# A change to a kernel

A Trainium2 kernel in raw Bass. Each change is traced through the code before it is run; then its result is given, and at the end why.

## The inputs

From the reference program:

~~~python
D_MODEL = 1024
BATCH = 1
SEQ = 256
DEPTH = 1
DEC_BATCH = 8
DEC_SEQ = 1
PAST_LEN = 2048
PAGE_SIZE = 128
MIX_W = D_MODEL
CONV_W = MIX_W // 2
CONV_GROUPS = 4
CONV_K = 3
RET_W = MIX_W // 2
RET_HEADS = 4
RET_HD = RET_W // RET_HEADS
RET_CHUNK = 128
ROPE_BASE = 10000.0
PROJ_W = 3 * CONV_W + 4 * RET_W
N_EXPERTS = 32
TOP_K = 4
D_FF = D_MODEL
SWIGLU_LIMIT = 7.0
SWIGLU_ALPHA = 1.702
EXPERT_BLOCK = 128
RMS_EPS = 1e-6
GN_EPS = 1e-5
kernel_name = "hymba_conv_retention_moe_step"
_drawn_inputs = setup_inputs
def setup_inputs(seed: int = 0) -> dict:
    key = jax.random.key(seed)
    ks = jax.random.split(key, 20)
    f32 = jnp.float32
    nrm = lambda k, s, sc: jax.random.normal(k, s, f32) * sc
    return {
        "x_prompt": nrm(ks[0], (BATCH, SEQ, D_MODEL), 1.0),
        "x_sample": nrm(ks[1], (DEC_BATCH, DEC_SEQ, D_MODEL), 1.0),
        "state_conv": nrm(ks[2], (DEPTH, DEC_BATCH, CONV_K - 1, CONV_W), 1.0),
        "state_ret": nrm(ks[3], (DEPTH, DEC_BATCH, RET_HEADS, RET_HD, RET_HD), 0.5),
        "norm_mix": 1.0 + nrm(ks[4], (DEPTH, D_MODEL), 0.02),
        "w_in": nrm(ks[5], (DEPTH, D_MODEL, PROJ_W), D_MODEL ** -0.5),
        "conv_w": nrm(ks[6], (DEPTH, CONV_K, CONV_W), CONV_K ** -0.5),
        "ret_norm": 1.0 + nrm(ks[7], (DEPTH, RET_W), 0.02),
        "w_out": nrm(ks[8], (DEPTH, MIX_W, D_MODEL), MIX_W ** -0.5),
        "norm_ffn": 1.0 + nrm(ks[9], (DEPTH, D_MODEL), 0.02),
        "w_router": nrm(ks[10], (DEPTH, D_MODEL, N_EXPERTS), D_MODEL ** -0.5),
        "b_router": nrm(ks[11], (DEPTH, N_EXPERTS), 0.01),
        "w_up": nrm(ks[12], (DEPTH, N_EXPERTS, D_MODEL, 2 * D_FF), D_MODEL ** -0.5),
        "b_up": nrm(ks[13], (DEPTH, N_EXPERTS, 2 * D_FF), 0.01),
        "w_down": nrm(ks[14], (DEPTH, N_EXPERTS, D_FF, D_MODEL), D_FF ** -0.5),
        "b_down": nrm(ks[15], (DEPTH, N_EXPERTS, D_MODEL), 0.01),
        "norm_final": 1.0 + nrm(ks[16], (D_MODEL,), 0.02),
    }
def setup_inputs(seed=0):
    import zlib
    import numpy as np
    out = dict(_drawn_inputs(seed))
    spreads = {}
    factors = {'ret_norm': 4.154, 'b_router': 2.799, 'b_up': 8.0, 'b_down': 22.117, 'norm_final': 8.176}
    for name, (base, spread) in spreads.items():
        noise = np.random.default_rng([zlib.crc32(name.encode()), seed]).standard_normal(out[name].shape)
        drawn = base * np.exp(spread * noise) if base else spread * noise
        out[name] = __import__('jax').numpy.asarray(drawn.astype(out[name].dtype))
    for name, factor in factors.items():
        out[name] = (out[name] * factor).astype(out[name].dtype)
    return out
~~~

## The kernel

This version passes the check below. Parts that the changes do not touch are left out, as marked.

~~~python
from contextlib import ExitStack
import concourse.bass as bass
from concourse import mybir
F32 = mybir.dt.float32
BF16 = mybir.dt.bfloat16
I32 = mybir.dt.int32
U32 = mybir.dt.uint32
ALU = mybir.AluOpType
ACT = mybir.ActivationFunctionType
AX = mybir.AxisListType
P = 128
D = 1024
SEQ = 256
NS = 8
T = SEQ + NS
CT = 3
CONV_W = 512
HEADS = 4
HD = 128
CHUNK = 128
PROJ = 7 * 512
E = 32
TOP = 4
FF = 1024
KT = D // P
CAP = 64
# ... lines 27 to 29 left out
RMS_EPS = 1e-6
GN_EPS = 1e-5
W = 256
UC = 4
DC = 2
CPR = UC + DC
FIRST = CPR
RING = 9
TOK = [(0, 128), (128, 128), (256, NS)]
XC, GB, GC, Q, K, V, G = range(7)
ORDER = [K, Q, V, GC, XC, G, GB]
def hybrid_layer(nc, x_prompt, x_sample, state_conv, state_ret, norm_mix, w_in, conv_w, ret_norm, w_out,
# ... lines 42 to 47 left out
    with ExitStack() as top:
        def make(ctx):
            def sb(name, shape, dt=F32):
                return ctx.enter_context(nc.sbuf_tensor(name, shape, dt))
            return sb
        def sem(name):
            return top.enter_context(nc.semaphore(name))
        sb = make(top)
        ring_a = sb("ring_a", [P, FIRST, 4 * FF])
        ring_b = sb("ring_b", [P, RING - FIRST, 4 * FF])
        ident = sb("ident", [P, P])
        slots = sb("slots", [P, P])
        minus_half = sb("minus_half", [P, 1])
        x_tok = sb("x_tok", [P, CT, D])
        h_tok = sb("h_tok", [P, CT, D])
        vec = sb("vec", [P, 104])
        pick = sb("pick", [P, CT, CAP])
        pick_b = sb("pick_b", [P, CT, CAP], BF16)
        xn_s = sb("xn_s", [P, D], BF16)
        rankm = sb("rankm", [P, CT, E])
        gates = sb("gates", [P, CT, E])
        bias_up = sb("bias_up", [P, E, 2, KT])
        counts = sb("counts", [P, E], I32)
        most = sb("most", [P, 1], I32)
        bank = top.enter_context(nc.psum_tensor("bank", [P, 8, 512], F32))
# ... lines 73 to 76 left out
        landed = [sem(f"landed{s}") for s in range(RING)]
        slots_in = sem("slots_in")
        pick_ready = sem("pick_ready")
        out_done = sem("out_done")
        stream = [("u", 0, j) for j in range(UC)]
# ... lines 82 to 85 left out
        def chunk_src(chunk):
            kind, e, j = chunk
            return w_up_v[e, j] if kind == "u" else w_down_v[e, j]
        def last_src(p, c):
            return w_down[0, E - 1, c * 4 * P:(c + 1) * 4 * P, p * 512:(p + 1) * 512].rearrange("(p k) n -> p k n", k=4)
        with ExitStack() as ph:
            sb = make(ph)
            carved = [0, 0]
            def carve(pair, *shape):
                size = int(np.prod(shape))
                view = ring_b[:, pair, carved[pair]:carved[pair] + size]
                carved[pair] += size
                if len(shape) == 2:
# ... lines 99 to 123 stand in the diff
            sample32 = h_tok[0:HEADS * NS, 0, 0:3 * HD].rearrange("p (a d) -> p a d", a=3)
            k_part = h_tok[:, 1, 0:32]
            q_part = h_tok[:, 1, 32:64]
            v_part = h_tok[:, 1, 64:64 + HD]
            o_part = h_tok[:, 1, 192:192 + HD]
            scores = h_tok[:, 2, :].rearrange("p (c h n) -> p c h n", c=2, h=HEADS)
            q_xi = h_tok[:, 0, 512:1024].rearrange("p (h n) -> p h n", h=HEADS)
# ... lines 131 to 140 stand in the diff
            ident_in = sem("ident_in")
            rows_in = sem("rows_in")
            misc_in = sem("misc_in")
            state_in = sem("state_in")
            win = [sem(f"win{s}") for s in range(2)]
            v_chain = sem("v_chain")
            a_chain = sem("a_chain")
            g_chain = sem("g_chain")
# ... lines 149 to 154 left out
            proj_psum = sem("proj_psum")
# ... lines 156 to 174 left out
            mean_psum = sem("mean_psum")
            dev_ready = sem("dev_ready")
            var_psum = sem("var_psum")
            std_ready = sem("std_ready")
            mix_ready = sem("mix_ready")
# ... lines 180 to 189 stand in the diff
            exp_ready = sem("exp_ready")
            mask_ready = sem("mask_ready")
            rank_psum = sem("rank_psum")
            bu_in = sem("bu_in")
            bu_psum = sem("bu_psum")
            bu_ready = sem("bu_ready")
            x_zero = sem("x_zero")
            xn_zero = sem("xn_zero")
            xn_ready = sem("xn_ready")
            xc_used = sem("xc_used")
# ... lines 200 to 212 stand in the diff
            idxf = rt[:, 228:228 + CT * TOP].rearrange("p (c k) -> p c k", c=CT)
            gsum = rt[:, 252:252 + CT]
            mask = rt[:, 256:256 + CT * E].rearrange("p (c e) -> p c e", c=CT)
            ONEH = CT * TOP * E
            onehot = qr[:, :, :].rearrange("p h n -> p (h n)")[:, 0:ONEH].rearrange("p (c k e) -> p c k e", c=CT, k=TOP)
# ... lines 218 to 234 stand in the diff
                sp.wait_ge(snew, 1)
                sp.dma_start(ret_sample[0].rearrange("b h (x d) e -> (b h x) d e", x=4), state).then_inc(state_out, 16)
                sp.wait_ge(ncv_rows, 1)
                sp.dma_start(conv_prompt[0, 0], nc_rows[0:2, :]).then_inc(out_done, 16)
                sp.dma_start(conv_sample[0, :, 1, :], nc_rows[2:2 + NS, :]).then_inc(out_done, 16)
            @block.sync
            def _(sp):
                sp.dma_start(x_tok[:, 0, :], x_prompt[0, 0:P]).then_inc(x_in[0], 16)
                sp.dma_start(ident[:], c_square[:, 0, :]).then_inc(ident_in, 16)
                sp.dma_start(x_tok[:, 1, :], x_prompt[0, P:SEQ]).then_inc(x_in[1], 16)
                sp.wait_ge(x_zero, 1)
                sp.dma_start(x_tok[0:NS, 2, :], x_sample.rearrange("b s d -> (b s) d")).then_inc(x_in[2], 16)
                sp.dma_start(rows[0:8, :], norm_mix.rearrange("a (k p) -> (a k) p", p=P)).then_inc(rows_in, 16)
                sp.dma_start(rows[8:12, :], ret_norm.rearrange("a (k p) -> (a k) p", p=P)).then_inc(rows_in, 16)
                sp.dma_start(rows[12:24, :], conv_w[0].rearrange("j (m p) -> (j m) p", p=P)).then_inc(rows_in, 16)
                sp.dma_start(rows[24:88, :], state_conv[0].rearrange("b j (m p) -> (b j m) p", p=P)).then_inc(rows_in, 16)
                sp.dma_start(rows[88:96, :], norm_ffn.rearrange("a (k p) -> (a k) p", p=P)).then_inc(rows_in, 16)
                sp.dma_start(g_pairs, norm_ffn[0].rearrange("(c n) -> c n", c=4)).then_inc(rows_in, 16)
                sp.dma_start(square[:], c_square[:, 1:8, :]).then_inc(const_in, 16)
                sp.dma_start(rope[:], c_rope).then_inc(const_in, 16)
                sp.dma_start(xi[:], c_xi[:, 0:HEADS, :]).then_inc(const_in, 16)
                sp.dma_start(zeta[:], c_xi[:, HEADS, 0:HEADS]).then_inc(const_in, 16)
                sp.dma_start(route[:], c_route).then_inc(const_in, 16)
                for j in range(2):
                    sp.dma_start(w_ring[:, j], mix_src(j)).then_inc(win[j], 16)
                sp.dma_start(slots[:], c_slots).then_inc(slots_in, 16)
                sp.dma_start(state, state_ret[0].rearrange("b h (x d) e -> (b h x) d e", x=4)).then_inc(state_in, 16)
                sp.dma_start(w_rt[:], w_router[0].rearrange("(k p) e -> p k e", p=P)).then_inc(misc_in, 16)
                sp.dma_start(b_rt[:], b_router.partition_broadcast(P)[:, 0, :]).then_inc(misc_in, 16)
# ... lines 264 to 274 stand in the diff
                            sp.wait_ge(bu_psum, 1)
                        elif j == 13:
                            sp.wait_ge(summed, 5)
                        elif j == 15:
                            store_states(sp)
                        if j % 2 and k < 5:
                            sp.dma_start(ring_a[:, k, :], chunk_src(stream[k])).then_inc(landed[k], 16)
# ... lines 282 to 287 stand in the diff
                pool.memset(x_tok[:, 2, :], 0.0).then_inc(x_zero, 1)
                pool.memset(minus_half[:], -0.5).then_inc(g_chain, 1)
                pool.memset(xn_s[:], 0.0).then_inc(xn_zero, 1)
                chain = [1]
                def root(out, in_, eps, n):
                    chain[0] += 1
                    pool.tensor_scalar(out, in_, eps, None, ALU.add).then_inc(g_chain, 1)
                    pool.wait_ge(g_chain, chain[0])
                    return pool.tensor_tensor(out, out, minus_half[0:n].broadcast_to(list(out.shape)), ALU.pow)
                def scale(summed, at):
                    for c, (t0, n) in enumerate(TOK):
# ... lines 299 to 309 stand in the diff
                    return pe.transpose(out, in_, ident[0:n, 0:n])
                pe.wait_ge(ident_in, 16)
                for k in range(KT):
                    for c, (t0, n) in enumerate(TOK):
                        if k == 0:
                            pe.wait_ge(x_scaled, c + 1)
                        if k == 0 and c == 1:
                            pe.wait_ge(rows_in, 16 * 6)
                            turn(bank[:, 7, 0:96], rows[0:96, :], 96)
                            for pair in range(2):
                                mm = turn(bank[:, 7, 96 + 4 * pair:100 + 4 * pair], g_pairs[:, pair:2 * P - 1 + pair:2], 4)
# ... lines 321 to 325 left out
                def project(j):
                    for m in range(4):
                        i = 4 * j + m
                        slot = i // 2 % 2
# ... lines 330 to 349 left out
                for j in range(2 * FF // P):
                    at = j // 4 * 4 * P + j % 4
# ... lines 352 to 371 left out
                for c in range(2):
                    for h in range(HEADS):
                        at = slice(c * CHUNK, (c + 1) * CHUNK)
# ... lines 375 to 404 left out
                for h in range(HEADS):
                    pe.matmul(bank[:, 4 + h, 0:T], square[:, MEAN, :], tmp[:, h, :],
                              start=True, stop=True).then_inc(mean_psum, 1)
                next(last)
                for h in range(HEADS):
                    pe.wait_ge(dev_ready, h + 1)
                    pe.matmul(bank[:, 4 + h, 0:T], square[:, MEAN, :], vt[:, h, :],
                              start=True, stop=True).then_inc(var_psum, 1)
                next(last)
                pe.wait_ge(std_ready, 1)
                for m in range(4):
                    mm = turn(bank[0:2 + NS, 4, m * P:(m + 1) * P], nc_t[:, m, :], P)
                mm.then_inc(ncv_psum, 1)
# ... lines 418 to 473 stand in the diff
                chain = [0]
                def link(ins):
                    chain[0] += 1
                    ins.then_inc(a_chain, 1)
                    act.wait_ge(a_chain, chain[0])
                for c, (t0, n) in enumerate(TOK):
# ... lines 480 to 482 left out
                    nc.scalar.activation(junk[0:n], x_tok[0:n, c, :].rearrange("p (a b) -> p a b", a=4), ACT.Square,
                                         scale=D ** -0.5, accum_out=small[0:n, c:c + 1]).then_inc(ssq_done, 1)
# ... lines 485 to 487 left out
                nc.scalar.activation(vec[:, 0:96], bank[:, 7, 0:96], ACT.Copy).then_inc(vec_ready, 1)
                act.wait_ge(vec_ready, 1)
                for k in range(KT):
                    act.wait_ge(xnt_psum, k + 1)
                    nc.scalar.activation(xnt[:, k, :], bank[:, k, 0:T], ACT.Copy,
                                         scale=vec[:, k:k + 1]).then_inc(xnt_ready, 1)
# ... lines 494 to 510 left out
                for b, dst in ((0, k_tok), (1, k_tok), (2, v_tok), (3, v_tok)):
                    act.wait_ge(kv_tok_psum, b + 1)
                    for h in range(HEADS):
                        ins = nc.scalar.activation(dst[:, b % 2, h, :], bank[:, 4 + b, h * HD:(h + 1) * HD], ACT.Copy,
                                                   scale=zeta[:, h:h + 1] if b < 2 else 1.0)
# ... lines 516 to 518 left out
                for c in range(2):
                    act.wait_ge(o_psum, c + 1)
                    nc.scalar.activation(tmp[:, :, c * P:(c + 1) * P],
                                         bank[:, 4 + c, :].rearrange("p (h n) -> p h n", h=HEADS),
                                         ACT.Copy).then_inc(o_ready, 1)
                for m in range(4):
                    act.wait_ge(proj_psum, 4 * 5 + m + 1)
                    nc.scalar.activation(sg[:, m, :], bank[:, m, 0:T], ACT.Silu).then_inc(proj_out, 1)
                act.wait_ge(eps_ready, 1)
                for h in range(HEADS):
                    act.wait_ge(var_psum, h + 1)
                    nc.scalar.activation(vt[:, h, :], bank[:, 4 + h, 0:T], ACT.Sqrt,
# ... lines 531 to 568 stand in the diff
                chain = [0]
                def link(ins):
                    chain[0] += 1
                    ins.then_inc(v_chain, 1)
                    dve.wait_ge(v_chain, chain[0])
                tt, ts, stt = nc.vector.tensor_tensor, nc.vector.tensor_scalar, nc.vector.scalar_tensor_tensor
                nc.vector.memset(small[:, 14:15], GN_EPS).then_inc(eps_ready, 1)
                nc.vector.memset(small[:, 6:12], 0.0).then_inc(small_zero, 1)
                for c, (t0, n) in enumerate(TOK):
                    dve.wait_ge(scale_ready, c + 1)
                    ts(h_tok[0:n, c, :], x_tok[0:n, c, :], small[0:n, 3 + c:4 + c], None, ALU.mult).then_inc(x_scaled, 1)
# ... lines 580 to 582 left out
                for k in range(KT):
                    ins = ts(w_rt[:, k, :], w_rt[:, k, :], vec[:, 88 + k:89 + k], None, ALU.mult)
# ... lines 585 to 642 left out
                for h in range(HEADS):
                    ins = stt(out=state1[:, h, :], in0=state1[:, h, :], scalar=float(gammas[h][1]),
# ... lines 645 to 671 left out
                def gate_conv(m):
                    dve.wait_ge(proj_psum, 24 + m + 1)
                    tt(mix_in[:, m, :], mix_in[:, m, :], bank[:, m, 0:T], ALU.mult).then_inc(gated, 1)
                for h in range(HEADS):
                    dve.wait_ge(mean_psum, h + 1)
                    link(tt(tmp[:, h, :], tmp[:, h, :], bank[:, 4 + h, 0:T], ALU.subtract))
                    tt(vt[:, h, :], tmp[:, h, :], tmp[:, h, :], ALU.mult).then_inc(dev_ready, 1)
                gate_conv(0)
                dve.wait_ge(dev_ready, HEADS)
                link(tt(tmp[:, :, :], tmp[:, :, :], sg[:, :, :], ALU.mult))
                gate_conv(1)
                for h in range(HEADS):
                    dve.wait_ge(std_ready, h + 1)
                    link(nc.vector.reciprocal(vt[:, h, :], vt[:, h, :]))
                    tt(mix_in[:, 4 + h, :], tmp[:, h, :], vt[:, h, :], ALU.mult).then_inc(mix_ready, 1)
                    if h == 2:
# ... lines 688 to 738 stand in the diff
                link(nc.vector.tensor_reduce(gates[:], prod.rearrange("p c k e -> p c e k"), AX.X, ALU.add))
        with ExitStack() as ph:
            sb = make(ph)
            xg = sb("xg", [P, 512])
            xs = sb("xs", [P, 2, KT, CAP])
            h_rows = sb("h_rows", [P, FF])
            hb = sb("hb", [P, 2, KT, CAP])
            sig = sb("sig", [P, KT, CAP])
            av = sb("av", [P, KT, CAP])
# ... lines 748 to 752 left out
            b_down_sb = g_fin[0:E, :]
# ... lines 754 to 784 left out
            bd_in = sem("bd_in")
# ... lines 786 to 799 left out
            H, Y, X, HT, C = 0, 2, 3, 4, 6
            YL, CL = (Y, H), (C, HT)
            SUMS = CT * (E + 2)
            LAST = E * CPR
# ... lines 804 to 814 left out
            def each_overflow(eng, greatest, body, at_round=None, after=None):
                k = eng.alloc_register(f"rounds_{eng.engine.name}")
                eng.reg_mov(k, 0)
                with eng.If(greatest > CAP):
                    with eng.Fori(1, OVER) as r:
                        if at_round is not None:
                            at_round(r)
                        with eng.Fori(0, E) as e:
                            count = eng.value_load(counts[0:1, bass.ds(e, 1)], min_val=0, max_val=T)
                            with eng.If(count > r * CAP):
                                body(e, eng.snap(k, min_val=0, max_val=E * OVER))
                                eng.reg_add(k, k, 1)
                    if after is not None:
                        after(eng.snap(k, min_val=0, max_val=E * OVER))
# ... lines 829 to 835 stand in the diff
                        for c in range(2):
                            sp.dma_start(ring(s)[:, c * 2 * FF:(c + 1) * 2 * FF].rearrange("p (k n) -> p k n", k=4),
                                         last_src(s - LAST + 2, c)).then_inc(landed[s % RING] if c == 0 else last_in[s - LAST + 2], 16)
                        continue
                    if s == RING - 1:
# ... lines 841 to 848 stand in the diff
                def overflow(e, k):
                    sp.wait_ge(mm_done, k * CPR + LAST)
                    for j in range(CPR):
                        sp.dma_start(ring(j), w_up_v[e, j] if j < UC else w_down_v[e, j - UC]).then_inc(landed[j], 16)
                each_overflow(sp, greatest_load(sp), overflow)
                for c in range(2):
                    sp.wait_ge(fin_ready, c + 1)
                    sp.wait_ge(fin_rows, c + 1)
                    sp.dma_start(y_prompt[0, c * P:(c + 1) * P, :], h_tok[:, c, :]).then_inc(stored, 16)
                sp.wait_ge(fin_ready, 3)
                sp.wait_ge(fin_rows, 3)
                sp.dma_start(y_sample.rearrange("b s d -> (b s) d"), h_tok[0:NS, 2, :]).then_inc(stored, 16)
# ... lines 861 to 878 left out
            def _(pe):
# ... lines 880 to 899 left out
                def turn_x(n):
                    pe.wait_ge(xg_copied, n + 1)
                    for j in range(4):
                        at = j // 2 * 2 * P + j % 2
# ... lines 904 to 938 left out
                def combine(n, c):
                    t0, m = TOK[c]
# ... lines 941 to 958 left out
                    for half in range(2):
                        at = slice(half * CAP, (half + 1) * CAP)
# ... lines 961 to 969 left out
                def combine_last(p, c):
                    t0, m = TOK[c]
# ... lines 972 to 976 left out
                    for half in range(2):
                        at = slice(half * CAP, (half + 1) * CAP)
# ... lines 979 to 981 left out
                def bias(c):
                    t0, m = TOK[c]
# ... lines 984 to 1083 left out
            def _(act):
# ... lines 1085 to 1117 left out
                def square_part(p, c, done):
                    n = TOK[c][1]
                    nc.scalar.activation(sig[0:n].rearrange("p j s -> p (j s)"), h_tok[0:n, c, p * 512:(p + 1) * 512],
                                         ACT.Square, scale=D ** -0.5,
                                         accum_out=st[0:n, 3 * p + c:3 * p + c + 1]).then_inc(done, 1)
# ... lines 1123 to 1332 left out
    xi = np.zeros((P, HEADS + 1, CHUNK), f)
# ... lines 1334 to 1337 left out
    half = HD // 2
    inv = (f(10000.0) ** (-np.arange(half, dtype=f) / f(half))).astype(f)
    at = np.concatenate([np.arange(SEQ), np.full(NS, 2048)]).astype(f)
# ... lines 1341 to 1345 left out
    route = np.zeros((P, E + CT + 33), f)
# ... lines 1347 to 1351 left out
    slots = np.tile(np.arange(P, dtype=f) % CAP, (P, 1))
# ... lines 1353 to 1358 left out
def build(nc, inputs):
# ... lines 1360 to 1362 left out
    for name, a in [(n, inputs[n]) for n in _INS] + list(consts.items()):
        a = np.ascontiguousarray(a)
        arrays[f"in_{name}"] = a
        args.append(nc.dram_tensor(f"in_{name}", a.shape, mybir.dt.from_np(a.dtype), kind="ExternalInput").ap())
# ... lines 1367 to 1376 left out
~~~

## The check

Each version is built for the chip and then run in the instruction-level simulator with its race detector on. The run must end, and the outputs must be finite and agree with the reference within bounds. A version can fail by a data race, a semaphore race, a deadlock, NaN or inf, wrong values, a read of memory that it has not written, or a refusal by the build. The simulator fills memory that was never written with NaN and refuses most reads of bytes that still belong to an earlier tile.

## Change 1, to the kernel above

~~~diff
--- before.py
+++ after.py
@@ -99,25 +99,26 @@
                     return view.rearrange("p (a b) -> p a b", a=shape[0])
                 return view.rearrange("p (a b c) -> p a b c", a=shape[0], b=shape[1])
             w_ring = ring_b[:, 2, :].rearrange("p (s k w) -> p s k w", s=2, k=KT)
-            xnt = carve(0, KT, T)
             kr = carve(0, HEADS, T)
             rope = carve(0, 2, T)
-            w_rt = carve(0, KT, E)
+            packed = carve(0, 3, NS * HEADS)
+            carved[0] = 2 * FF
+            k_tok = carve(0, 2, HEADS, HD)
+            v_tok = carve(0, 2, HEADS, HD)
             mix_in = carve(1, KT, T)
-            v_tok = carve(1, 2, HEADS, HD)
-            square = carve(1, 7, P)
+            tmp = carve(1, HEADS, T)
+            xi = carve(1, HEADS, CHUNK)
+            w_rt = sb("w_rt", [P, KT, E])
+            xnt = sb("xnt", [P, KT, T])
+            square = sb("square", [P, 7, P])
             qr = sb("qr", [P, HEADS, T])
             vt = sb("vt", [P, HEADS, T])
             sg = sb("sg", [P, HEADS, T])
-            tmp = sb("tmp", [P, HEADS, T])
-            xi = sb("xi", [P, HEADS, CHUNK])
             zeta = sb("zeta", [P, HEADS])
             route = sb("route", [P, E + CT + 33])
             rows = sb("rows", [P, P])
             u_pad = sb("u_pad", [P, HEADS, SEQ + 2])
-            packed = sb("packed", [P, 3, NS * HEADS])
             u_s = sb("u_s", [P, HEADS, NS])
-            k_tok = sb("k_tok", [P, 2, HEADS, HD])
             small = sb("small", [P, 16])
             state = ring_a[:, 5, :].rearrange("p (d e) -> p d e", e=HD)
             outer = ring_a[:, 4, :].rearrange("p (d e) -> p d e", e=HD)
@@ -131,10 +132,13 @@
             state1 = h_tok[:, 1, 512:1024].rearrange("p (h n) -> p h n", h=HEADS)
             g_pairs = k_tok[0:4, 0, 0:2, :].rearrange("p h e -> p (h e)")
             nc_t = sb("nc_t", [P, HEADS, 2 + NS])
-            nc_rows = v_tok[0:2 + NS, 0, :, :].rearrange("p h e -> p (h e)")
+            nc_rows = u_pad[:].rearrange("p h n -> p (h n)")[0:2 + NS, 0:CONV_W]
             b_rt = sb("b_rt", [P, E])
             UPPER, MEAN, ONES, DECAY = 0, 1, 2, 3
-            TOKEN_BANK = ((2, 3, 4), (5, 6, 4))
+            HT0, MISC, LOGIT, RANK = 5, 7, 64, 160
+            COUNT = RANK + CT * E
+            wo_slot = [ring_b[:, pair, at:at + 2 * FF].rearrange("p (k w) -> p k w", k=4)
+                       for pair in (0, 2) for at in (0, 2 * FF)]
             decay = square[:, DECAY:DECAY + HEADS, :]
             x_in = [sem(f"x_in{c}") for c in range(CT)]
             const_in = sem("const_in")
@@ -180,10 +184,17 @@
             ncv_ready = sem("ncv_ready")
             ncv_psum = sem("ncv_psum")
             ncv_rows = sem("ncv_rows")
+            wo_in = [sem(f"wo_in{i}") for i in range(4)]
             wo_psum = sem("wo_psum")
-            wo_out = sem("wo_out")
+            ws_psum = sem("ws_psum")
+            hs_copied = sem("hs_copied")
+            hs_in = sem("hs_in")
+            h0_ready = sem("h0_ready")
+            h1_ready = sem("h1_ready")
+            h2_ready = sem("h2_ready")
+            ht_act = sem("ht_act")
+            ht_dve = sem("ht_dve")
             ht_psum1 = sem("ht_psum1")
-            h_ready = sem("h_ready")
             ssq2 = sem("ssq2")
             lg_psum = sem("lg_psum")
             top_ready = sem("top_ready")
@@ -200,13 +211,11 @@
             gated = sem("gated")
             w_rt_ready = sem("w_rt_ready")
             small_zero = sem("small_zero")
-            logits_read = sem("logits_read")
-            lg_copied = sem("lg_copied")
             scale_ready = sem("scale_ready")
             eps_ready = sem("eps_ready")
             state1_out = sem("state1_out")
             state_out = sem("state_out")
-            rt = kr[:, :, :].rearrange("p h n -> p (h n)")
+            rt = qr[:, :, :].rearrange("p h n -> p (h n)")[:, CT * TOP * E:]
             logit = rt[:, 0:CT * E].rearrange("p (c e) -> p c e", c=CT)
             top8 = rt[:, 96:96 + CT * 8].rearrange("p (c e) -> p c e", c=CT)
             gate = rt[:, 216:216 + CT * TOP].rearrange("p (c k) -> p c k", c=CT)
@@ -218,17 +227,22 @@
             prod = vt[:, :, :].rearrange("p h n -> p (h n)")[:, 0:ONEH].rearrange("p (c k e) -> p c k e", c=CT, k=TOP)
             idx8 = sb("idx8", [P, CT, 8], U32)
             b_up_sb = ring_a[0:E, 3, 0:2 * FF]
-            lg_rows = sg[0:E, 0, :]
             junk = u_pad[:, :, 0:256]
+            sg_flat = sg[:].rearrange("p h n -> p (h n)")
+            hs_part = sg_flat[:, 0:2 * P]
+            junk2 = sg_flat[:, 512:1024]
+            h_t = [xnt[:].rearrange("p k t -> p (k t)")[:, c * D:(c + 1) * D].rearrange("p (k t) -> p k t", k=KT)
+                   for c in range(2)]
+            h_t.append(vt[:].rearrange("p h n -> p (h n)")[:, 512:512 + KT * NS].rearrange("p (k t) -> p k t", k=KT))
             block = ph.enter_context(nc.Block())
             w_in_v = w_in[0].rearrange("(k p) n -> p k n", p=P)
-            w_out_v = w_out[0].rearrange("(k p) n -> p k n", p=P)
             def mix_src(j):
-                if j < 2 * len(ORDER):
-                    at = ORDER[j // 2] * 512 + j % 2 * W
-                    return w_in_v[:, :, at:at + W]
-                j -= 2 * len(ORDER)
-                return w_out_v[:, :, j * W:(j + 1) * W]
+                at = ORDER[j // 2] * 512 + j % 2 * W
+                return w_in_v[:, :, at:at + W]
+            def out_src(i):
+                n, late = i // 2, i % 2
+                rows = slice(0, 4 * P) if late else slice(4 * P, 8 * P)
+                return w_out[0, rows, n * 512:(n + 1) * 512].rearrange("(k p) w -> p k w", p=P)
             def store_states(sp):
                 sp.wait_ge(s2_ready, 1)
                 sp.dma_start(ret_prompt[0, 0].rearrange("h d e -> d h e"), state1).then_inc(state1_out, 16)
@@ -264,11 +278,14 @@
                 sp.dma_start(b_up_sb, b_up[0]).then_inc(bu_in, 16)
                 sp.dma_start(conv_sample[0, :, 0, :], state_conv[0, :, 1, :]).then_inc(out_done, 16)
                 for j in range(2, 2 * len(ORDER) + 4):
-                    if j < 2 * len(ORDER) + 2:
+                    if j < 2 * len(ORDER):
                         sp.wait_ge(proj_psum, 2 * (j - 1))
+                        sp.dma_start(w_ring[:, j % 2], mix_src(j)).then_inc(win[j % 2], 16)
                     else:
-                        sp.wait_ge(wo_psum, 2 * (j - 2 * len(ORDER) - 1))
-                    sp.dma_start(w_ring[:, j % 2], mix_src(j)).then_inc(win[j % 2], 16)
+                        i = j - 2 * len(ORDER)
+                        if i >= 2:
+                            sp.wait_ge(proj_psum, 2 * (2 * len(ORDER) - 3 + i))
+                        sp.dma_start(wo_slot[i], out_src(i)).then_inc(wo_in[i], 16)
                     if j >= 5:
                         k = (j - 5) // 2
                         if j == 11:
@@ -282,6 +299,13 @@
                         elif j == 16:
                             sp.wait_ge(state_out, 16)
                             sp.dma_start(ring_a[:, 5, :], chunk_src(stream[5])).then_inc(landed[5], 16)
+                sp.wait_ge(hs_copied, 8)
+                for g in range(4):
+                    sp.dma_start(h_tok[0:NS, 2, :].rearrange("p (n g t) -> p g n t", n=2, g=4)[:, g],
+                                 hs_part[32 * g:32 * g + NS, :].rearrange("p (n t) -> p n t", n=2)).then_inc(hs_in, 16)
+                sp.wait_ge(wo_psum, 4)
+                for s in range(FIRST, RING - 1):
+                    sp.dma_start(ring_b[:, s - FIRST, :], chunk_src(stream[s])).then_inc(landed[s], 16)
                 sp.wait_ge(state1_out, 16)
             @block.gpsimd
             def _(pool):
@@ -299,11 +323,14 @@
                         pool.wait_ge(summed, c + 1)
                         root(small[0:n, at + 3 + c:at + 4 + c], small[0:n, at + c:at + c + 1], RMS_EPS, n).then_inc(scale_ready, 1)
                 scale(ssq_done, 0)
-                pool.wait_ge(ssq2, 2 * CT)
-                chain[0] += 1
-                pool.tensor_tensor(small[:, 9:12], small[:, 6:9], small[:, 9:12], ALU.add).then_inc(g_chain, 1)
-                pool.wait_ge(g_chain, chain[0])
-                root(small[:, 9:12], small[:, 9:12], RMS_EPS, P).then_inc(scale_ready, 1)
+                for i, c in enumerate((0, 2, 1)):
+                    n = TOK[c][1]
+                    pool.wait_ge(ssq2, 2 * i + 2)
+                    chain[0] += 1
+                    pool.tensor_tensor(small[0:n, 9 + c:10 + c], small[0:n, 6 + c:7 + c], small[0:n, 9 + c:10 + c],
+                                       ALU.add).then_inc(g_chain, 1)
+                    pool.wait_ge(g_chain, chain[0])
+                    root(small[0:n, 9 + c:10 + c], small[0:n, 9 + c:10 + c], RMS_EPS, n).then_inc(scale_ready, 1)
             @block.tensor
             def _(pe):
                 def turn(out, in_, n):
@@ -418,56 +445,83 @@
                 next(last)
                 pe.wait_ge(std_ready, 4)
                 pe.wait_ge(ncv_rows, 1)
-                def by_token(m):
-                    pe.wait_ge(wo_out, m + 1)
-                    if m == 4:
-                        pe.wait_ge(h_ready, 3)
-                        pe.wait_ge(ssq2, 3)
-                    for c, (t0, n) in enumerate(TOK):
-                        turn(bank[0:n, TOKEN_BANK[m // 4][c], (m % 4) * P:(m % 4 + 1) * P], xnt[:, m, t0:t0 + n],
-                             P).then_inc(ht_psum1, 1)
-                    if m == 0:
-                        pe.wait_ge(w_rt_ready, 1)
-                    pe.matmul(bank[0:E, 7, 0:T], w_rt[:, m, :], xnt[:, m, :], start=(m == 0),
-                              stop=(m == KT - 1)).then_inc(lg_psum, 1)
-                for m in range(KT):
-                    slot = m // 2 % 2
-                    if m % 2 == 0:
-                        pe.wait_ge(win[slot], 16 * (len(ORDER) + m // 4 + 1))
-                    if m < 2:
-                        pe.wait_ge(gated, 3 + m)
-                    else:
-                        pe.wait_ge(wo_out, m - 1)
-                    for k in (4, 5, 6, 7, 0, 1, 2, 3):
-                        for c, (t0, n) in enumerate(TOK) if k == 0 else ():
-                            pe.matmul(bank[:, m % 2, t0:t0 + n], x_tok[0:n, c, m * P:(m + 1) * P], ident[0:n, 0:n],
-                                      start=False, stop=False)
-                        if m == 0:
-                            if k >= 4:
-                                pe.wait_ge(mix_ready, k - 3)
-                            else:
-                                pe.wait_ge(gated, k + 1)
-                        mm = pe.matmul(bank[:, m % 2, 0:T], w_ring[:, slot, k, m % 2 * P:(m % 2 + 1) * P],
-                                       mix_in[:, k, :], start=(k == 4), stop=(k == 3))
-                    mm.then_inc(wo_psum, 1)
-                    if m:
-                        by_token(m - 1)
-                by_token(KT - 1)
-                pe.wait_ge(lg_copied, 1)
-                for c, (t0, n) in enumerate(TOK):
-                    mm = turn(bank[0:n, 0, c * E:(c + 1) * E], lg_rows[:, t0:t0 + n], E)
-                mm.then_inc(lg_psum, 1)
-                pe.wait_ge(logits_read, 1)
+                def out_rows(c, i):
+                    n, late = i // 2, i % 2
+                    if c == 0:
+                        pe.wait_ge(wo_in[i], 16)
+                    for a in range(4):
+                        if c == 0 and n == 0:
+                            pe.wait_ge(gated, a + 1) if late else pe.wait_ge(mix_ready, a + 1)
+                        k = a if late else 4 + a
+                        mm = pe.matmul(bank[:, 2 * c + n, :], mix_in[:, k, c * P:(c + 1) * P], wo_slot[i][:, a, :],
+                                       start=(late == 0 and a == 0), stop=(late == 1 and a == 3))
+                    if late:
+                        mm.then_inc(wo_psum, 1)
+                def out_samples(i):
+                    n, late = i // 2, i % 2
+                    for a in range(4):
+                        k = a if late else 4 + a
+                        for g in range(4):
+                            mm = pe.matmul(bank[32 * g:32 * g + NS, 4, n * P:(n + 1) * P], mix_in[:, k, SEQ:T],
+                                           wo_slot[i][:, a, g * P:(g + 1) * P],
+                                           start=(late == 0 and a == 0), stop=(late == 1 and a == 3))
+                    if late:
+                        mm.then_inc(ws_psum, 1)
+                def turn_rows(c, n):
+                    for a in range(4):
+                        at = slice((4 * n + a) * P, (4 * n + a + 1) * P)
+                        mm = turn(bank[:, HT0 + n, a * P:(a + 1) * P], h_tok[:, c, at], P)
+                    mm.then_inc(ht_psum1, 1)
+                def logits(c, ks):
+                    n = TOK[c][1]
+                    for k in ks:
+                        mm = pe.matmul(bank[0:n, MISC, LOGIT + c * E:LOGIT + (c + 1) * E], h_t[c][:, k, 0:n],
+                                       w_rt[:, k, :], start=(k == 0), stop=(k == KT - 1))
+                    return mm
+                def rank(c, which, of, start, stop):
+                    return pe.matmul(bank[:, MISC, RANK + c * E:RANK + (c + 1) * E], square[:, which, :],
+                                     mask[:, of, :], start=start, stop=stop)
+                pe.wait_ge(gated, 1)
+                for i in range(4):
+                    out_rows(0, i)
+                    out_samples(i)
+                out_rows(1, 0)
+                pe.wait_ge(h0_ready, 2)
+                turn_rows(0, 0)
+                turn_rows(0, 1)
+                out_rows(1, 1)
+                pe.wait_ge(ht_act, 2)
+                pe.wait_ge(w_rt_ready, 1)
+                logits(0, range(KT)).then_inc(lg_psum, 1)
+                pe.wait_ge(h2_ready, 1)
+                for k in range(KT):
+                    mm = turn(bank[:, MISC, k * NS:(k + 1) * NS], h_tok[0:NS, 2, k * P:(k + 1) * P], NS)
+                mm.then_inc(ht_psum1, 1)
+                out_rows(1, 2)
+                pe.wait_ge(ht_act, 3)
+                logits(2, range(KT)).then_inc(lg_psum, 1)
+                pe.wait_ge(h1_ready, 1)
+                turn_rows(1, 0)
                 pe.wait_ge(mask_ready, 1)
-                flat = mask.rearrange("p c e -> p (c e)")
-                pe.matmul(bank[:, 3, 0:CT * E], square[:, UPPER, :], flat, start=True, stop=False)
-                for b in range(1, CT):
-                    mm = pe.matmul(bank[:, 3, b * E:CT * E], square[:, ONES, :], flat[:, 0:(CT - b) * E],
-                                   start=False, stop=(b == CT - 1))
-                mm.then_inc(rank_psum, 1)
-                for c in range(CT):
-                    mm = pe.matmul(bank[:, 4, 0:E], square[:, ONES, :], mask[:, c, :],
-                                   start=(c == 0), stop=(c == CT - 1))
+                rank(0, UPPER, 0, True, True).then_inc(rank_psum, 1)
+                out_rows(1, 3)
+                pe.wait_ge(mask_ready, 2)
+                rank(2, UPPER, 2, True, False)
+                rank(2, ONES, 0, False, True).then_inc(rank_psum, 1)
+                rank(1, ONES, 0, True, False)
+                rank(1, ONES, 2, False, False)
+                pe.wait_ge(h1_ready, 2)
+                turn_rows(1, 1)
+                pe.wait_ge(ht_act, 4)
+                logits(1, range(4))
+                pe.wait_ge(ht_act, 5)
+                pe.wait_ge(ht_dve, 1)
+                logits(1, range(4, KT)).then_inc(lg_psum, 1)
+                pe.wait_ge(mask_ready, 3)
+                rank(1, UPPER, 1, False, True).then_inc(rank_psum, 1)
+                for i, c in enumerate((0, 2, 1)):
+                    mm = pe.matmul(bank[:, MISC, COUNT:COUNT + E], square[:, ONES, :], mask[:, c, :],
+                                   start=(i == 0), stop=(i == CT - 1))
                 mm.then_inc(rank_psum, 1)
             @block.scalar
             def _(act):
@@ -531,38 +585,60 @@
                                          bias=small[:, 14:15]).then_inc(std_ready, 1)
                 act.wait_ge(ncv_psum, 1)
                 nc.scalar.activation(nc_rows, bank[0:2 + NS, 4, :], ACT.Copy).then_inc(ncv_rows, 1)
-                def squares(half):
-                    for c, (t0, n) in enumerate(TOK):
-                        act.wait_ge(ht_psum1, 3 * (4 * half + 3) + c + 1)
-                        i = CT * half + c
-                        if i:
-                            act.wait_ge(ssq2, i)
-                        at = (6, 9)[half] + c
-                        nc.scalar.activation(junk[0:n, 0:2, :], bank[0:n, TOKEN_BANK[half][c], :]
-                                             .rearrange("p (a b) -> p a b", a=2), ACT.Square, scale=D ** -0.5,
-                                             accum_out=small[0:n, at:at + 1]).then_inc(ssq2, 1)
-                for m in range(KT):
-                    act.wait_ge(wo_psum, m + 1)
-                    nc.scalar.activation(xnt[:, m, :], bank[:, m % 2, 0:T], ACT.Copy).then_inc(wo_out, 1)
-                    if m == 0:
-                        act.wait_ge(small_zero, 1)
-                    if m == 4:
-                        squares(0)
-                act.wait_ge(lg_psum, KT)
-                nc.scalar.activation(lg_rows, bank[0:E, 7, 0:T], ACT.Copy).then_inc(lg_copied, 1)
-                squares(1)
-                act.wait_ge(top_ready, 1)
-                nc.scalar.activation(gate, gate, ACT.Exp).then_inc(exp_ready, 1)
-                act.wait_ge(scale_ready, CT + 1)
-                for c, (t0, n) in enumerate(TOK):
-                    act.wait_ge(h_ready, CT + c + 1)
-                    if c == 0:
-                        act.wait_ge(wo_psum, KT)
+                def square_rows(c, n, at):
+                    if at:
+                        act.wait_ge(ssq2, at)
+                    rows = TOK[c][1]
+                    nc.scalar.activation(junk2[0:rows], h_tok[0:rows, c, n * 512:(n + 1) * 512], ACT.Square,
+                                         scale=D ** -0.5, accum_out=small[0:rows, 6 + 3 * n + c:7 + 3 * n + c]
+                                         ).then_inc(ssq2, 1)
+                for n in range(2):
+                    act.wait_ge(ws_psum, n + 1)
+                    for g in range(4):
+                        nc.scalar.activation(hs_part[32 * g:32 * g + NS, n * P:(n + 1) * P],
+                                             bank[32 * g:32 * g + NS, 4, n * P:(n + 1) * P], ACT.Copy).then_inc(hs_copied, 1)
+                for n in range(2):
+                    act.wait_ge(h0_ready, n + 1)
+                    square_rows(0, n, n)
+                for n in range(2):
+                    act.wait_ge(ht_psum1, n + 1)
+                    nc.scalar.activation(h_t[0][:, 4 * n:4 * n + 4, :],
+                                         bank[:, HT0 + n, :].rearrange("p (k t) -> p k t", k=4), ACT.Copy).then_inc(ht_act, 1)
+                act.wait_ge(h2_ready, 1)
+                for n in range(2):
+                    square_rows(2, n, 2 + n)
+                act.wait_ge(ht_psum1, 3)
+                nc.scalar.activation(h_t[2], bank[:, MISC, 0:KT * NS].rearrange("p (k t) -> p k t", k=KT),
+                                     ACT.Copy).then_inc(ht_act, 1)
+                def exponents(i, c):
+                    act.wait_ge(top_ready, i + 1)
+                    nc.scalar.activation(gate[:, c, :], gate[:, c, :], ACT.Exp).then_inc(exp_ready, 1)
+                exponents(0, 0)
+                act.wait_ge(ht_psum1, 4)
+                nc.scalar.activation(h_t[1][:, 0:4, :], bank[:, HT0, :].rearrange("p (k t) -> p k t", k=4),
+                                     ACT.Copy).then_inc(ht_act, 1)
+                act.wait_ge(h1_ready, 1)
+                square_rows(1, 0, 4)
+                exponents(1, 2)
+                act.wait_ge(h1_ready, 2)
+                square_rows(1, 1, 5)
+                act.wait_ge(ht_psum1, 5)
+                nc.scalar.activation(h_t[1][:, 6:8, :], bank[:, HT0 + 1, 256:512].rearrange("p (k t) -> p k t", k=2),
+                                     ACT.Copy).then_inc(ht_act, 1)
+                def normalize(i, c):
+                    n = TOK[c][1]
+                    act.wait_ge(scale_ready, CT + i + 1)
                     nc.scalar.activation(xn[0:n, c, :], h_tok[0:n, c, :], ACT.Copy,
                                          scale=small[0:n, 9 + c:10 + c]).then_inc(xn_ready, 1)
+                act.wait_ge(wo_psum, 4)
+                normalize(0, 0)
+                normalize(1, 2)
+                normalize(2, 1)
+                exponents(2, 1)
                 act.wait_ge(xn_zero, 1)
-                for c, (t0, n) in enumerate(TOK):
-                    act.wait_ge(xn_ready, c + 1)
+                for i, c in enumerate((0, 2, 1)):
+                    act.wait_ge(xn_ready, i + 1)
+                    n = TOK[c][1]
                     nc.scalar.activation(piece(c, 0)[0:n], xn[0:n, c, :], ACT.Copy)
             @block.vector
             def _(dve):
@@ -688,51 +764,62 @@
                         gate_conv(2)
                 gate_conv(3)
                 link(nc.vector.memset(rt[:, :], 0.0))
+                def add_rows(c, n, done):
+                    dve.wait_ge(wo_psum, 2 * c + n + 1)
+                    at = slice(n * 512, (n + 1) * 512)
+                    tt(h_tok[:, c, at], bank[:, 2 * c + n, :], x_tok[:, c, at], ALU.add).then_inc(done, 1)
+                top = top8[:, :, 0:TOP]
+                iota = route[:, 0:E]
+                def choose(i, c):
+                    n = TOK[c][1]
+                    dve.wait_ge(lg_psum, i + 1)
+                    dve.wait_ge(scale_ready, CT + i + 1)
+                    link(stt(out=logit[0:n, c, :], in0=bank[0:n, MISC, LOGIT + c * E:LOGIT + (c + 1) * E],
+                             scalar=small[0:n, 9 + c:10 + c], in1=b_rt[0:n, :], op0=ALU.mult, op1=ALU.add))
+                    link(nc.vector.max(top8[:, c, :], logit[:, c, :]))
+                    link(nc.vector.max_index(idx8[:, c, :], top8[:, c, :], logit[:, c, :]))
+                    tt(gate[:, c, :], top[:, c, :], top8[:, c, 0:1].broadcast_to([P, TOP]), ALU.subtract).then_inc(top_ready, 1)
+                    link(nc.vector.tensor_copy(idxf[:, c, :], idx8[:, c, 0:TOP]))
+                    link(tt(onehot[:, c], iota.rearrange("p (a e) -> p a e", a=1).broadcast_to([P, TOP, E]),
+                            idxf[:, c, :].rearrange("p (k a) -> p k a", a=1).broadcast_to([P, TOP, E]), ALU.is_equal))
+                    ins = nc.vector.tensor_reduce(mask[:, c, :], onehot[:, c].rearrange("p k e -> p e k"), AX.X, ALU.add)
+                    if c == 2:
+                        link(ins)
+                        ins = tt(mask[:, c, :], mask[:, c, :], route[:, E + c:E + c + 1].broadcast_to([P, E]), ALU.mult)
+                    ins.then_inc(mask_ready, 1)
+                def place_tokens(i, c):
+                    dve.wait_ge(mask_ready, i + 1)
+                    dve.wait_ge(rank_psum, i + 1)
+                    link(stt(out=rankm[:, c, :], in0=bank[:, MISC, RANK + c * E:RANK + (c + 1) * E], scalar=1.0,
+                             in1=mask[:, c, :], op0=ALU.add, op1=ALU.mult))
+                    link(ts(rankm[:, c, :], rankm[:, c, :], -1.0, None, ALU.add))
+                    return tt(pick[:, c, :], slots[:, 0:CAP], rankm[:, c, 0:1].broadcast_to([P, CAP]), ALU.is_equal)
+                add_rows(0, 0, h0_ready)
+                add_rows(0, 1, h0_ready)
+                dve.wait_ge(hs_in, 64)
+                tt(h_tok[0:NS, 2, :], h_tok[0:NS, 2, :], x_tok[0:NS, 2, :], ALU.add).then_inc(h2_ready, 1)
+                add_rows(1, 0, h1_ready)
+                choose(0, 0)
+                dve.wait_ge(slots_in, 16)
+                link(place_tokens(0, 0))
+                choose(1, 2)
                 dve.wait_ge(state1_out, 16)
-                for half in range(2):
-                    for c, (t0, n) in enumerate(TOK):
-                        dve.wait_ge(ht_psum1, 3 * (4 * half + 3) + c + 1)
-                        dve.wait_ge(ssq2, CT * half + c + 1)
-                        nc.vector.tensor_copy(h_tok[0:n, c, half * 512:(half + 1) * 512],
-                                              bank[0:n, TOKEN_BANK[half][c], :]).then_inc(h_ready, 1)
-                dve.wait_ge(scale_ready, CT + 1)
-                dve.wait_ge(lg_psum, KT + 1)
-                for c, (t0, n) in enumerate(TOK):
-                    ins = stt(out=logit[0:n, c, :], in0=bank[0:n, 0, c * E:(c + 1) * E], scalar=small[0:n, 9 + c:10 + c],
-                              in1=b_rt[0:n, :], op0=ALU.mult, op1=ALU.add)
-                ins.then_inc(logits_read, 1)
-                dve.wait_ge(logits_read, 1)
-                for c in range(CT):
-                    link(nc.vector.max(top8[:, c, :], logit[:, c, :]))
-                    nc.vector.max_index(idx8[:, c, :], top8[:, c, :], logit[:, c, :]).then_inc(v_chain, 1)
-                    chain[0] += 1
-                top = top8[:, :, 0:TOP]
-                tt(gate, top, top8[:, :, 0:1].broadcast_to([P, CT, TOP]), ALU.subtract).then_inc(top_ready, 1)
-                dve.wait_ge(v_chain, chain[0])
-                link(nc.vector.tensor_copy(idxf, idx8[:, :, 0:TOP]))
-                iota = route[:, 0:E]
+                add_rows(1, 1, h1_ready)
+                dve.wait_ge(ht_psum1, 5)
+                nc.vector.tensor_copy(h_t[1][:, 4:6, :], bank[:, HT0 + 1, 0:256].rearrange("p (k t) -> p k t", k=2)
+                                      ).then_inc(ht_dve, 1)
+                link(place_tokens(1, 2))
+                for a in (32, 64):
+                    nc.vector.tensor_copy(rankm[a:a + NS, 2, :], rankm[0:NS, 2, :])
+                choose(2, 1)
+                place_tokens(2, 1).then_inc(pick_ready, 1)
                 each = [P, CT * TOP, E]
-                link(tt(onehot.rearrange("p c k e -> p (c k) e"), iota.rearrange("p (a e) -> p a e", a=1).broadcast_to(each),
-                        idxf.rearrange("p c (k a) -> p (c k) a", a=1).broadcast_to(each), ALU.is_equal))
-                link(nc.vector.tensor_reduce(mask, onehot.rearrange("p c k e -> p c e k"), AX.X, ALU.add))
-                tt(mask, mask, route[:, E:E + CT].rearrange("p (c a) -> p c a", a=1).broadcast_to([P, CT, E]),
-                   ALU.mult).then_inc(mask_ready, 1)
-                dve.wait_ge(exp_ready, 1)
+                dve.wait_ge(exp_ready, CT)
                 link(nc.vector.tensor_reduce(gsum, gate, AX.X, ALU.add))
                 link(nc.vector.reciprocal(gsum, gsum))
                 link(tt(gate, gate, gsum.rearrange("p (c a) -> p c a", a=1).broadcast_to([P, CT, TOP]), ALU.mult))
-                dve.wait_ge(rank_psum, 1)
-                link(stt(out=rankm[:], in0=bank[:, 3, 0:CT * E].rearrange("p (c e) -> p c e", c=CT), scalar=1.0,
-                         in1=mask, op0=ALU.add, op1=ALU.mult))
-                link(ts(rankm[:], rankm[:], -1.0, None, ALU.add))
-                dve.wait_ge(slots_in, 16)
-                tt(pick[:], slots[:, 0:CAP].rearrange("p (a s) -> p a s", a=1).broadcast_to([P, CT, CAP]),
-                   rankm[:, :, 0:1].broadcast_to([P, CT, CAP]), ALU.is_equal).then_inc(pick_ready, 1)
-                dve.wait_ge(pick_ready, 1)
-                for a in (32, 64):
-                    nc.vector.tensor_copy(rankm[a:a + NS, 2, :], rankm[0:NS, 2, :])
-                dve.wait_ge(rank_psum, 2)
-                link(nc.vector.tensor_copy(counts[:], bank[:, 4, 0:E]))
+                dve.wait_ge(rank_psum, CT + 1)
+                link(nc.vector.tensor_copy(counts[:], bank[:, MISC, COUNT:COUNT + E]))
                 link(nc.vector.tensor_reduce(most[:], counts[:], AX.X, ALU.max))
                 link(tt(prod.rearrange("p c k e -> p (c k) e"), onehot.rearrange("p c k e -> p (c k) e"),
                         gate.rearrange("p c (k a) -> p (c k) a", a=1).broadcast_to(each), ALU.mult))
@@ -829,7 +916,8 @@
                 return eng.snap(k, min_val=0, max_val=E * OVER)
             @block.sync
             def _(sp):
-                for s in range(FIRST, LAST):
+                sp.dma_start(b_down_sb, b_down[0]).then_inc(bd_in, 16)
+                for s in (RING, RING - 1, *range(RING + 1, LAST)):
                     if s >= RING:
                         sp.wait_ge(mm_done, s - RING + 1)
                     if s >= LAST - 2:
@@ -841,8 +929,6 @@
                         sp.wait_ge(xg_psum, 2)
                         sp.wait_ge(split_done, CT)
                     sp.dma_start(ring(s), chunk_src(stream[s])).then_inc(landed[s % RING], 16)
-                    if s == FIRST:
-                        sp.dma_start(b_down_sb, b_down[0]).then_inc(bd_in, 16)
                     if s == 2 * RING:
                         sp.dma_start(g_fin[:], norm_final.rearrange("(a d) -> a d", a=1)
                                      .partition_broadcast(P)[:, 0, :]).then_inc(gf_in, 16)
~~~

### Trace

1. Hunks in order.
 - Carving: `xnt`, `w_rt`, `square` become own tensors; `kr`, `rope`, `packed`, `k_tok`, `v_tok` sit in ring_b pair 0; `mix_in`, `tmp`, `xi` in pair 1.
 - `nc_rows` moves onto `u_pad`; `HT0, MISC, LOGIT, RANK = 5, 7, 64, 160`; `wo_slot` takes pairs 0 and 2.
 - Semaphores: `wo_in`, `ws_psum`, `hs_copied`, `hs_in`, `h0/h1/h2_ready`, `ht_act`, `ht_dve` new.
 - `rt` moves to the tail of `qr`; `hs_part`, `junk2` on `sg`; `h_t` on `xnt` and `vt`.
 - SP: w_out loads into `wo_slot`, sample-row DMAs, early ring loads.
 - Pool: RMS scale per token tile, order 0, 2, 1.
 - PE: output projection by rows, transposes, logits, ranks, counts.
 - ACT and DVE: matching rewrite per tile.
 - Phase 2 SP: load order `(RING, RING - 1, ...)`, `b_down_sb` first.

2. Carving. Pair 0: `kr` 4*264 = 1056, `rope` 528, `packed` 96, total 1680, under the 2048 at which `carved[0]` is set; then 1024 + 1024 ends at 4096. Pair 1: 2112 + 1056 + 512 = 3680 of 4096. Nothing overlaps.

3. w_out loads. Does any of them land on live weights? At j = 16, i = 2, SP waits `proj_psum` for 2*(14-3+2) = 26; `wo_slot[2]` is w_ring slot 0, which held chunk 12, output units 25 and 26. At j = 17 the count is 28, for slot 1. Both close. For i = 0 and 1 the bytes are `kr`, `rope`, `packed`, then `k_tok`, `v_tok`; the printed waits before them are `proj_psum` 24 at j = 13 and `summed` 5. The readers of those tensors are partly left out, so this stays undecided.

4. `nc_rows` on `u_pad`. The ACT copy waits `ncv_psum`, which PE raises after `std_ready`; that follows `var_psum`, hence DVE's `dev_ready`. The convolution must already feed `gate_conv`, but its own lines are left out. Nothing printed contradicts the reuse. `junk2` has replaced the later use of `junk`, so the rows are not overwritten during the store.

5. Sample rows. For n = 0..1 and g = 0..3 the copies raise `hs_copied` to 8; SP waits 8. Four DMAs raise `hs_in` to 64; DVE waits 64. The split `(n g t)` with t = 128 matches column n*512 + g*128 of w_out. Each output starts on partition 32g, a legal column tile. Values agree.

6. Bank 4. Can ACT read it while PE writes? ACT waits `ws_psum` 1 and copies columns 0:128 of each quadrant; PE goes on to `out_samples(2)`, which writes columns 128:256 of the same quadrants, with no wait on `hs_copied`. The Trainium skill's PSUM page says two engines on one bank and quadrant collide even at disjoint columns. The overlap depends on timing: PE first needs `wo_in[2]`, which may delay it. A possible conflict, noted for ranking. DVE's logit reads in bank 7 beside PE's later writes are of the same kind, as are ACT and DVE reading halves of bank 6 after `ht_psum1` 5.

7. RMS order. `ssq2` runs 1..6 as tile 0 (two halves), tile 2, tile 1; Pool waits 2, 4, 6 for c = 0, 2, 1. `scale_ready` then becomes 4, 5, 6, matching `CT + i + 1`. This closes.

8. Transposes and logits. `ht_psum1`: tile 0 gives 1 and 2, the sample tile 3, tile 1 gives 4 and 5. `ht_act`: 1, 2 for tile 0, 3 samples, 4 and 5 for tile 1. PE waits 2, 3, 4, 5 plus `ht_dve` 1. `turn_rows(1, 0)` reuses bank 5 after `ht_act` 3, so ACT has read it. DVE's `lg_psum` waits 1, 2, 3 match the issue order 0, 2, 1. No cycle: DVE's `choose(2, 1)` needs `lg_psum` 3, whose producers need only earlier DVE work.

9. Bank 7's accumulation groups. Logits, the sample transposes, ranks and counts all share bank `MISC`. Which groups are open when another `start=True` is issued there? In PE program order:
 - `logits(0, range(KT))` starts and stops; the sample transposes finish; `logits(2, ...)` starts and stops.
 - `rank(0, UPPER, 0, True, True)` is a single matmul.
 - `rank(2, UPPER, 2, True, False)`, then `rank(2, ONES, 0, False, True)`, adjacent, closes.
 - `rank(1, ONES, 0, True, False)` starts at columns 192:224; `rank(1, ONES, 2, False, False)` adds. The group stays open.
 - `turn_rows(1, 1)` writes bank 6 only.
 - `logits(1, range(4))`: its k = 0 matmul has `start=(k == 0)` true, on columns 96:128 of bank 7, with n = 128 partitions, all four quadrants.
 - `logits(1, range(4, KT))` ends its own group.
 - `rank(1, UPPER, 1, False, True)` is then meant to complete the open group.

10. What does that start do to the open group? The Trainium skill's PSUM page says the first-matmul flag clears the written bits of the whole 2 KiB bank in each quadrant written, leaving data, and a later matmul without the flag overwrites where the bit is clear. Columns 192:224 receive no write between the k = 0 logit matmul and the UPPER matmul. Their bits are therefore clear, and the UPPER product replaces the two ONES sums instead of adding.

11. Consequence. For tile 1 the rank should be tokens of tiles 0 and 2 choosing that expert, plus the count above within the tile. Only the last part remains. With 128 tokens, 4 of 32 experts each, tile 0 contributes about 16 tokens per expert, so tile 1's ranks restart at 0. `place_tokens(2, 1)` computes `rankm` from these values, and `pick` matches slots that tile 0 already holds. Two tokens are gathered into one slot as a sum. All finite; the counts, with their own `start=(i == 0)` group afterwards, remain right. PE issues in this fixed order, so timing cannot avoid it.

12. Phase 2 order. Loading `RING` before `RING - 1` keeps each `landed` count, since slot 0's reload waits `mm_done` 1 and chunks 6 and 7 were issued in phase 1 after `wo_psum` 4. Chunk 8 precedes chunk 9 in use, and chunk 0 has landed already, so PE can raise `mm_done` 1. This closes.

13. Ranking. The bank sharing of step 6 is a possible conflict on some timings. The cleared rank group of steps 9 to 11 occurs on every schedule and on a chip corrupts the routing of tile 1 without an error. The forecast is finite outputs that disagree with the reference.

Verdict before the run: it gives wrong values (chance of passing: 5 in 100).

### Result

The version failed with a data race.

~~~text
PsumBankConflict: PSUM bank conflict (core 0): Activation READ(bank) and the earlier PE WRITE(bank) both use PSUM bank 4, partitions 0-31, and nothing orders them: the earlier instruction is PE instruction #376 and engine Activation is only synchronized with PE instructions through #367.
Prior Instruction I-623 :  PE Matmult out=[dt.float32@bank_set+2176:[[4096, 8], [1, 128]]] in=[dt.float32@ring_b_set+8704:[[12288, 128], [1, 128]], dt.float32@ring_b_set+5672:[[12288, 128], [1, 8]]] start_tensor_calc=False stop_tensor_calc=False tile_size=(128, 32) tile_position=(0, 0) 
Current Instruction I-857 : ACT Activation wait:S[ws_psum]>=1 out=[dt.float32@sg_set:[[1056, 8], [1, 128]]] in=[dt.float32@bank_set+2048:[[4096, 8], [1, 128]], 0, 1, 0] func=ActivationFunctionType.Copy  update:S[hs_copied]++1
~~~

## Trying a fix

Step 6 found this. I-857 reads bank 4 from offset 2048 after ws_psum 1, ordered through PE #367; I-623, PE #376, writes from 2176. The copies must wait for ws_psum 2. Banks 6 and 7 need order or separation too, which cures steps 9 to 11.

~~~diff
--- before.py
+++ after.py
@@ -138,4 +138,5 @@
             HT0, MISC, LOGIT, RANK = 5, 7, 64, 160
             COUNT = RANK + CT * E
+            HS_BANK, LOGIT_BANK, RANK_BANK = 4, (1, 0, 0), (MISC, 1, MISC)
             wo_slot = [ring_b[:, pair, at:at + 2 * FF].rearrange("p (k w) -> p k w", k=4)
                        for pair in (0, 2) for at in (0, 2 * FF)]
@@ -308,4 +309,5 @@
                     sp.dma_start(ring_b[:, s - FIRST, :], chunk_src(stream[s])).then_inc(landed[s], 16)
                 sp.wait_ge(state1_out, 16)
+                sp.wait_ge(out_done, 48)
             @block.gpsimd
             def _(pool):
@@ -476,9 +478,9 @@
                     n = TOK[c][1]
                     for k in ks:
-                        mm = pe.matmul(bank[0:n, MISC, LOGIT + c * E:LOGIT + (c + 1) * E], h_t[c][:, k, 0:n],
+                        mm = pe.matmul(bank[0:n, LOGIT_BANK[c], LOGIT + c * E:LOGIT + (c + 1) * E], h_t[c][:, k, 0:n],
                                        w_rt[:, k, :], start=(k == 0), stop=(k == KT - 1))
                     return mm
                 def rank(c, which, of, start, stop):
-                    return pe.matmul(bank[:, MISC, RANK + c * E:RANK + (c + 1) * E], square[:, which, :],
+                    return pe.matmul(bank[:, RANK_BANK[c], RANK + c * E:RANK + (c + 1) * E], square[:, which, :],
                                      mask[:, of, :], start=start, stop=stop)
                 pe.wait_ge(gated, 1)
@@ -496,5 +498,5 @@
                 pe.wait_ge(h2_ready, 1)
                 for k in range(KT):
-                    mm = turn(bank[:, MISC, k * NS:(k + 1) * NS], h_tok[0:NS, 2, k * P:(k + 1) * P], NS)
+                    mm = turn(bank[:, HS_BANK, k * NS:(k + 1) * NS], h_tok[0:NS, 2, k * P:(k + 1) * P], NS)
                 mm.then_inc(ht_psum1, 1)
                 out_rows(1, 2)
@@ -594,5 +596,5 @@
                                          ).then_inc(ssq2, 1)
                 for n in range(2):
-                    act.wait_ge(ws_psum, n + 1)
+                    act.wait_ge(ws_psum, 2)
                     for g in range(4):
                         nc.scalar.activation(hs_part[32 * g:32 * g + NS, n * P:(n + 1) * P],
@@ -609,5 +611,5 @@
                     square_rows(2, n, 2 + n)
                 act.wait_ge(ht_psum1, 3)
-                nc.scalar.activation(h_t[2], bank[:, MISC, 0:KT * NS].rearrange("p (k t) -> p k t", k=KT),
+                nc.scalar.activation(h_t[2], bank[:, HS_BANK, 0:KT * NS].rearrange("p (k t) -> p k t", k=KT),
                                      ACT.Copy).then_inc(ht_act, 1)
                 def exponents(i, c):
@@ -624,4 +626,5 @@
                 square_rows(1, 1, 5)
                 act.wait_ge(ht_psum1, 5)
+                act.wait_ge(ht_dve, 1)
                 nc.scalar.activation(h_t[1][:, 6:8, :], bank[:, HT0 + 1, 256:512].rearrange("p (k t) -> p k t", k=2),
                                      ACT.Copy).then_inc(ht_act, 1)
@@ -775,5 +778,5 @@
                     dve.wait_ge(lg_psum, i + 1)
                     dve.wait_ge(scale_ready, CT + i + 1)
-                    link(stt(out=logit[0:n, c, :], in0=bank[0:n, MISC, LOGIT + c * E:LOGIT + (c + 1) * E],
+                    link(stt(out=logit[0:n, c, :], in0=bank[0:n, LOGIT_BANK[c], LOGIT + c * E:LOGIT + (c + 1) * E],
                              scalar=small[0:n, 9 + c:10 + c], in1=b_rt[0:n, :], op0=ALU.mult, op1=ALU.add))
                     link(nc.vector.max(top8[:, c, :], logit[:, c, :]))
@@ -791,5 +794,5 @@
                     dve.wait_ge(mask_ready, i + 1)
                     dve.wait_ge(rank_psum, i + 1)
-                    link(stt(out=rankm[:, c, :], in0=bank[:, MISC, RANK + c * E:RANK + (c + 1) * E], scalar=1.0,
+                    link(stt(out=rankm[:, c, :], in0=bank[:, RANK_BANK[c], RANK + c * E:RANK + (c + 1) * E], scalar=1.0,
                              in1=mask[:, c, :], op0=ALU.add, op1=ALU.mult))
                     link(ts(rankm[:, c, :], rankm[:, c, :], -1.0, None, ALU.add))
~~~

Banks 0 and 1 are free after h0_ready 2, bank 4 after ht_act 2. Each further PE write to a bank then follows its last read through mask_ready or ht_act, and tile 1's open rank group shares bank 1 with none of tile 1's logits. The ht_dve wait orders the bank 6 reads. Waiting for out_done 48 guards nc_rows, whose space phase 2 likely reuses. No wait forms a cycle; the remaining risk is reuse in left-out lines, such as xn, so passing is somewhat likelier than failing. Chance of passing: 66 in 100.

The patched version passed the check.

The pass confirms that waiting for `ws_psum` 2 ends the reported conflict; it was not run on a chip. The patch cures the fault and gives up the overlap of the first ACT copies with `out_samples(2)` and `out_samples(3)`. That wait is one cure, not the only one: a PE wait for `hs_copied` 4 before `out_samples(2)` would also order the pair. For the rank group of steps 9 to 11 order between engines would not be enough; the separate bank is what cures it. The moves out of bank 7 and the `ht_dve` wait were not tested alone. The `out_done` wait rests on a guess at left-out lines and may add order that is not needed.

## Why change 1 failed

The deciding rule is on the Trainium skill's PSUM page: two engines on one bank and quadrant collide even at disjoint columns. Before the change, ACT's copy waited `act.wait_ge(wo_psum, m + 1)`, and PE came back to `bank[:, m % 2, ...]` only after `pe.wait_ge(wo_out, m - 1)`. On a chip, an overlap would raise error 1004 and could give ACT wrong data; not run.

The trace in hindsight. Step 6 found the pair but left it at "The overlap depends on timing" and "A possible conflict". It let a late `wo_in[2]` weaken the finding. That semaphore orders PE behind a DMA, not behind ACT, and the check asks for an order. Step 13 then ranked the pair below the rank group, although PE reaches bank 4 much earlier.

Steps 9 to 11 name a second fault that the printed flags and the PSUM page support. Its wrong values were not run. The patched version lacks it: `RANK_BANK` puts tile 1's rank group in bank 1, and `LOGIT_BANK` puts tile 1's logits in bank 0.

The other pairs of step 6 were also unordered: DVE's tile 0 logit read against the sample transposes in bank 7, and the two readers of bank 6. `LOGIT_BANK` and `HS_BANK` separate the first pair, and the `ht_dve` wait orders the second. Step 6 also leaves out pairs in bank 7, for example this one: after `rank_psum` 2, DVE's `place_tokens(1, 2)` reads the ranks while PE goes on to `logits(1, range(4))` with no wait for that read; `LOGIT_BANK` separates these. The printed message does not report any of these pairs.

To carry over. When an evacuation is split so that one engine reads part of a PSUM bank while PE fills other columns of the same quadrants, look for a wait that orders the two, either PE's write after the read or, as in this patch, the read after PE's write. Another bank, or other quadrants, also keeps them apart. A DMA wait that merely delays PE gives no such order.
